# A change to a kernel

A Trainium2 kernel in raw Bass for eight cores. Each change is traced through the code before it is run; then its result is given, and at the end why.

## The inputs

From the reference program:

~~~python
D_MODEL = 1024
BATCH = 32
SEQ = 2048
DEPTH = 1
DEC_BATCH = 32
DEC_SEQ = 16
PAST_LEN = 2048
CHUNK = 64
LRU_WIDTH = D_MODEL // 2
ATTN_WIDTH = D_MODEL - LRU_WIDTH
HEAD_DIM = 64
N_HEADS = ATTN_WIDTH // HEAD_DIM
N_LRU_BLOCKS = 8
LRU_BLOCK = LRU_WIDTH // N_LRU_BLOCKS
CONV_WIDTH = 4
LRU_C = 8.0
LEFT_CHUNKS = 8
BAND = (LEFT_CHUNKS + 1) * CHUNK
MAX_REL = 128
D_FF = ((8 * D_MODEL // 3 + 255) // 256) * 256
IN_COLS = 2 * LRU_WIDTH + 3 * ATTN_WIDTH
EPS = 1e-6
CACHE_ROWS = min(LEFT_CHUNKS * CHUNK, PAST_LEN)
def setup_inputs(seed: int = 0) -> dict:
    key = jax.random.key(seed)
    ks = jax.random.split(key, 24)
    f32 = jnp.float32
    def nrm(k, shape, s):
        return s * jax.random.normal(k, shape, f32)
    u = jax.random.uniform(ks[14], (DEPTH, LRU_WIDTH), f32, 0.9, 0.999)
    s = u ** (1.0 / LRU_C)
    lam = jnp.log(s) - jnp.log1p(-s)
    return {
        'x_prompt': nrm(ks[0], (BATCH, SEQ, D_MODEL), 1.0),
        'x_sample': nrm(ks[1], (DEC_BATCH, DEC_SEQ, D_MODEL), 1.0),
        'state_conv': nrm(ks[2], (DEPTH, DEC_BATCH, CONV_WIDTH - 1, LRU_WIDTH), 1.0),
        'state_lru': nrm(ks[3], (DEPTH, DEC_BATCH, LRU_WIDTH), 0.5),
        'cache_k': nrm(ks[4], (DEPTH, DEC_BATCH, CACHE_ROWS, N_HEADS, HEAD_DIM), 1.0),
        'cache_v': nrm(ks[5], (DEPTH, DEC_BATCH, CACHE_ROWS, N_HEADS, HEAD_DIM), 1.0),
        'norm_mix': 1.0 + nrm(ks[6], (DEPTH, D_MODEL), 0.05),
        'w_in': nrm(ks[7], (DEPTH, D_MODEL, IN_COLS), D_MODEL ** -0.5),
        'conv_w': nrm(ks[8], (DEPTH, CONV_WIDTH, LRU_WIDTH), CONV_WIDTH ** -0.5),
        'conv_b': nrm(ks[9], (DEPTH, LRU_WIDTH), 0.02),
        'lru_wa': nrm(ks[10], (DEPTH, N_LRU_BLOCKS, LRU_BLOCK, LRU_BLOCK), LRU_BLOCK ** -0.5),
        'lru_ba': nrm(ks[11], (DEPTH, LRU_WIDTH), 0.02),
        'lru_wx': nrm(ks[12], (DEPTH, N_LRU_BLOCKS, LRU_BLOCK, LRU_BLOCK), LRU_BLOCK ** -0.5),
        'lru_bx': nrm(ks[13], (DEPTH, LRU_WIDTH), 0.02),
        'lru_lambda': lam,
        'rel_bias': nrm(ks[15], (DEPTH, N_HEADS, 2 * MAX_REL + 1), 0.1),
        'norm_lru_out': 1.0 + nrm(ks[16], (DEPTH, LRU_WIDTH), 0.05),
        'norm_attn_out': 1.0 + nrm(ks[17], (DEPTH, ATTN_WIDTH), 0.05),
        'w_out': nrm(ks[18], (DEPTH, D_MODEL, D_MODEL), D_MODEL ** -0.5),
        'norm_ffn': 1.0 + nrm(ks[19], (DEPTH, D_MODEL), 0.05),
        'w_gate': nrm(ks[20], (DEPTH, D_MODEL, D_FF), D_MODEL ** -0.5),
        'w_up': nrm(ks[21], (DEPTH, D_MODEL, D_FF), D_MODEL ** -0.5),
        'w_down': nrm(ks[22], (DEPTH, D_FF, D_MODEL), D_FF ** -0.5),
        'norm_final': 1.0 + nrm(ks[23], (D_MODEL,), 0.05),
    }
~~~

## The kernel

This version passes the check below. Parts that the changes do not touch are left out, as marked.

~~~python
import numpy as np
from contextlib import ExitStack
import concourse.bass as bass
import concourse.mybir as mybir
from concourse.bass_utils import run_bass_kernel_spmd
F32 = mybir.dt.float32
BF16 = mybir.dt.bfloat16
AF = mybir.ActivationFunctionType
ALU = mybir.AluOpType
D = 1024
LW = 512
DFF = 2816
NF = 22
INC = 2560
EPS = 1e-6
# ... lines 16 to 24 left out
B_DN = list(range(19, 25))
NBLK = 25
NFW = 5
NMW = 5
# ... lines 29 to 35 stand in the diff
    for s in range(NSEQ):
        for t in range(NT):
            tiles.append(dict(kind="p", s=s, t=t, nb=4, nr=128, ntok=512, nseg=1, L=512, last=(t == NT - 1),
                              row0=s * SEQ + t * 512, woff=(t % 2) * 512, vblk=[(4 * t + b) % 8 for b in range(4)]))
    tiles.append(dict(kind="s", s=0, t=0, nb=1, nr=NS * DSEQ, ntok=NS * DSEQ, nseg=NS, L=DSEQ, last=True, row0=0,
# ... lines 41 to 55 left out
def rounds_of(T, NS):
# ... lines 57 to 60 left out
    for i, (m, hg, kb, fst, lst) in enumerate(us):
        if fst or len(out[-1]) == 3:
            out.append([])
        out[-1].append(i)
    return out + [[]]
def plan_of(T, NS):
# ... lines 67 to 89 stand in the diff
                put(25 + 7 * sq + half, "ckx", sq, half)
                put(26 + 7 * sq + half, "ck", sq, half)
            for i in range(4):
                put((28, 30, 31, 32)[i] + 7 * sq, "att", 4 * sq + i)
            put(29 + 7 * sq, "cv", sq, 0)
            put(30 + 7 * sq, "cv", sq, 1)
# ... lines 96 to 123 stand in the diff
    dt = lambda n, s, k="ExternalInput", d=F32: nc.dram_tensor(n, s, d, kind=k).ap()
    xp = dt("x_prompt", [NSEQ * SEQ, D])
    xs = dt("x_sample", [NS * DSEQ, D])
    state_conv = dt("state_conv", [NS, 3, LW])
    state_lru = dt("state_lru", [NS, LW])
# ... lines 129 to 162 left out
    tiles = tiles_of(NSEQ, SEQ, NS, DSEQ)
    J = len(tiles)
    BLK, UN, GRP, KV, LAST = [0], [0], [0], [0], [0]
    for T in tiles:
# ... lines 167 to 173 stand in the diff
    plans = [plan_of(T, NS) for T in tiles]
    mix = lambda p, s: plans[p][s] if p < J else []
    def chunk(j, s):
        return ("gu"[s % 2], s // 2) if s < 2 * NF else ("d", (s - 2 * NF) // 11, (s - 2 * NF) % 11)
    fturn, mturn, xturn, fn, mn, mlast = {}, {}, {}, [0] * 4, [0] * 3, 0
    f_loads, m_loads, now = [], [], 0
    def take_f(key, bank):
        fturn[key] = (bank, fn[bank])
        fn[bank] += 1
    def take_m(key, nbank):
        nonlocal mlast
        mlast = (mlast + 1) % nbank
        mturn[key] = (mlast, mn[mlast])
        mn[mlast] += 1
    xload_at = {}
    for p in range(J + 2):
        for s in range(NSLOTS):
            now += 1
            if p >= 2 and s < tiles[p - 2]["nb"]:
                xturn["n3", p - 2, s] = len(xturn)
            if p < J and 5 <= s < 5 + tiles[p]["nb"]:
# ... lines 195 to 203 left out
                        for b in range(tiles[j]["nb"]):
# ... lines 205 to 209 left out
            for step in mix(p, s):
                nbank = 3 if tiles[p]["kind"] == "p" else 2
# ... lines 212 to 217 left out
                elif kind == "att":
                    for i in rounds[p][a[0]]:
                        take_m(("s", p, i), nbank)
                if kind in ("sq1", "sq2"):
                    xturn["t" + kind[2], p, a[0]] = len(xturn)
                if kind == "ckx":
                    xturn["ck", p, a[0], a[1]] = len(xturn)
                if kind == "in" and a[0] % 2 == 0:
                    m_loads.append([(p, "in", a[0] // 2), ("in", p, a[0] + 1), now + 1])
                if kind in ("v", "k") and a[0] == 0:
                    for half in range(2):
                        m_loads.append([(p, kind, half), (kind, p, tiles[p]["nb"] - 1), now + tiles[p]["nb"] - 1])
                if kind == "o" and a == (0, 0):
                    for half in range(4):
                        m_loads.append([(p, "out", half), ("o", p, tiles[p]["nb"] - 1, 1), now + tiles[p]["nb"] - 1])
    xorder = list(xturn)
    fslot = {l[0]: i for i, l in enumerate(f_loads)}
    mslot = {l[0]: i for i, l in enumerate(m_loads)}
    order = [(f_loads[i - NFW][2] if i >= NFW else 0, 1, i, ("f", i)) for i in range(len(f_loads))]
    order += [(m_loads[i - NMW][2] if i >= NMW else 0, 0, i, ("m", i)) for i in range(len(m_loads))]
    order += [(xload_at[p, b] if p >= 1 else 0, -1, b, ("x", p, b)) for p, b in xload_at]
    slot0 = xload_at[J - 1, 0] - 5
    order += [(slot0 + 5, -2, 0, ("state",))]
    for sq in range(NS):
        for half in range(2):
            order += [(slot0 + (28 + 7 * (sq - 1) + half if sq else 10), 2, half, ("ck", sq, half)),
                      (slot0 + (31 + 7 * (sq - 1) + half if sq else 10), 3, half, ("cv", sq, half))]
    order = [o[3] for o in sorted(order, key=lambda o: o[:3])]
    with ExitStack() as es:
        sb = lambda n, s, d=F32: es.enter_context(nc.sbuf_tensor(n, s, d))
        sem = lambda n: es.enter_context(nc.semaphore(n))
# ... lines 249 to 251 left out
        actT = sb("actT", [128, 8, 512], BF16)
        ffnT = sb("ffnT", [128, 8, 512], BF16)
        hT = sb("hT", [128, NF, 512], BF16)
        tmp = sb("tmp", [128, 2, 4, 512])
        upre = sb("upre", [128, 4, 515])
        gbuf = sb("gbuf", [128, 4, 512])
# ... lines 258 to 260 left out
        ucb = sb("ucb", [128, 2, 512], BF16)
        y2 = sb("y2", [128, 2, 512], BF16)
        pT = sb("pT", [128, 4, 512], BF16)
        ya = sb("ya", [128, 4, 512])
        yab = sb("yab", [128, 2, 512], BF16)
# ... lines 266 to 268 left out
        scr = sb("scr", [128, 2, 512])
        gfin = sb("gfin", [128, D])
        gw = sb("gw", [128, 2, 4, 128], BF16)
        ident = sb("ident", [128, 128], BF16)
        ones = sb("ones", [128, 2], BF16)
# ... lines 274 to 279 stand in the diff
        psM = [pp("psM%d" % i) for i in range(3)]
        psO = pp("psO")
        CW = lambda j, c: cst[:, j * 4 + c: j * 4 + c + 1]
# ... lines 283 to 288 left out
        EM05 = cst[:, 40:41]
        EP05 = cst[:, 41:42]
        CBH = cst[:, 48:56]
        with ExitStack() as es1:
# ... lines 293 to 299 left out
            u_misc, u_e0, u_e1, u_e2 = sem("u_misc"), sem("u_e0"), sem("u_e1"), sem("u_e2")
# ... lines 301 to 362 left out
            def _(sp):
# ... lines 364 to 407 left out
            def _(g):
# ... lines 409 to 432 left out
            def _(v):
# ... lines 434 to 453 left out
                for blk in range(NBLK):
# ... lines 455 to 457 left out
                    for k, (iv, ov, gain) in enumerate(views(blk)):
                        if not on_act(parts[blk] + k):
                            if gain is None:
                                v.tensor_copy(out=ov, in_=iv).then_inc(u_cvt_dve, 1)
                            else:
                                v.tensor_scalar(out=ov, in0=iv, scalar1=gain, scalar2=None,
                                                op0=ALU.mult).then_inc(u_cvt_dve, 1)
            @block.scalar
            def _(a):
# ... lines 467 to 479 left out
        s_f = [sem("f%d" % i) for i in range(NFW)]
        s_m = [sem("m%d" % i) for i in range(NMW)]
        s_x = [sem("x%d" % b) for b in range(4)]
# ... lines 483 to 489 stand in the diff
        m_filled = [sem("m_filled%d" % i) for i in range(3)]
        m_taken = [sem("m_taken%d" % i) for i in range(3)]
        p_pv, p_dn = sem("p_pv"), sem("p_dn")
        a_sq1, a_ucb, a_gsq, a_e1, a_e2, a_tg, a_sqrt, a_sqA, a_sq2, a_tanh, a_sq3, a_cv = (
# ... lines 494 to 509 stand in the diff
        def wait_filled(e, key):
            e.wait_ge(m_filled[mturn[key][0]], mturn[key][1] + 1)
        def wait_taken(e, key):
            e.wait_ge(m_taken[mturn[key][0]], mturn[key][1] + 1)
        def wait_ffilled(e, key):
            e.wait_ge(f_filled[fturn[key][0]], fturn[key][1] + 1)
        def wait_ftaken(e, key):
            e.wait_ge(f_taken[fturn[key][0]], fturn[key][1] + 1)
        def wait_xsb(e, key):
            i = xturn[key] - 2
            if i >= 0:
                old = xorder[i]
                if old[0] == "n3":
                    e.wait_ge(a_sq3, BLK[old[1]] + old[2] + 1)
# ... lines 524 to 526 left out
        def _(pe):
            def free(key):
                if mturn[key][1]:
                    pe.wait_ge(m_taken[mturn[key][0]], mturn[key][1])
# ... lines 531 to 547 left out
            def feed_forward(j, s):
                T = tiles[j]
                nb, nr, TS, ck = T["nb"], T["nr"], slice(0, T["ntok"]), chunk(j, s)
                if ck[0] in "gu":
# ... lines 552 to 557 left out
                    wv = fw[:, fslot[j, "gu", f] % NFW, :].rearrange("p (g k c) -> p g k c", g=2, k=8)
# ... lines 559 to 563 left out
                else:
                    _, half, c = ck
# ... lines 566 to 570 left out
                    wv = w.rearrange("p (k c) -> p k c", c=512)
                    for b in range(nb):
# ... lines 573 to 575 left out
                        for kf in (2 * c, 2 * c + 1):
                            i = pe.matmul(psF[t][0:nr, :], lhsT=hT[:, kf, b * 128:b * 128 + nr], rhs=wv[:, kf % 4, :],
                                          start=(kf == 0), stop=(kf == NF - 1))
                        if c == 10:
                            i.then_inc(f_filled[t], 1)
                        elif b == nb - 1 and c % 2:
# ... lines 582 to 588 stand in the diff
                    m_loaded(p, "in", m // 2)
                wv = mw[:, mslot[p, "in", m // 2] % NMW, :].rearrange("p (a k c) -> p a k c", a=2, k=8)
                t = free(("in", p, m))
                for k in range(8):
                    i = pe.matmul(psM[t][:, TS], lhsT=wv[:, m % 2, k, :], rhs=actT[:, k, TS], start=(k == 0), stop=(k == 7))
                i.then_inc(m_filled[t], 1)
            def rows(p, T, which, b):
# ... lines 596 to 600 left out
                for k in range(8):
                    wv = mw[:, mslot[p, which, k // 4] % NMW, :].rearrange("p (k c) -> p k c", k=4)
# ... lines 603 to 605 left out
            def gates(p, T, c):
                TS = slice(0, T["ntok"])
# ... lines 608 to 621 left out
            def scores(p, T, u):
                m, hg, kb, _, _ = units[p][u]
# ... lines 624 to 642 left out
                                  skip_group_check=True)
                i.then_inc(m_filled[t], 1)
            def values(p, T, u):
# ... lines 646 to 656 stand in the diff
                        pe.wait_ge(a_cv, 4 * m + kb + 1)
                wait_taken(pe, ("s", p, u))
                ov = o[:, 0:260].rearrange("p (h d) -> p h d", h=4)
                for jj in range(4):
                    i = pe.matmul(ov[0:w, jj, :], lhsT=pT[0:nk, (UN[p] + u) % 4, jj * w:(jj + 1) * w],
                                  rhs=vext[0:nk, vb, hg * 4 + jj, 0:65], start=(fst and jj == 0), stop=(lst and jj == 3),
                                  skip_group_check=True)
                i.then_inc(p_pv, 1)
            def attention(p, T, i):
                if i == 0:
# ... lines 667 to 674 stand in the diff
                for u in rounds[p][i]:
                    if T["kind"] == "s" and u % 8 == 0 and u < 8 * NS:
                        for half in range(2):
                            wait_taken(pe, ("ck", p, u // 8, half))
                    scores(p, T, u)
            def y_transposes(p, T, b):
                nr = T["nr"]
                pe.wait_ge(d_yab, BLK[p] + b + 1)
# ... lines 683 to 687 left out
            def out(p, T, b, half):
                nr = T["nr"]
                if b == 0 and half == 0:
                    pe.wait_ge(d_yl, 4 * p + 4)
                    for i in range(4):
                        m_loaded(p, "out", i)
                if half == 0:
                    wait_taken(pe, ("tA", p, b))
# ... lines 696 to 703 stand in the diff
                    if p:
                        feed_forward(p - 1, s)
                    for kind, *a in mix(p, s):
                        T = tiles[p]
                        if kind == "t1":
# ... lines 709 to 728 left out
        def _(a):
            def feed_forward(j, s):
                ck, TS = chunk(j, s), slice(0, tiles[j]["ntok"])
# ... lines 732 to 738 left out
            def square3(j, b):
                nr, q = tiles[j]["nr"], xturn["n3", j, b] % 2
# ... lines 741 to 743 left out
                a.activation(out=xsb[0:nr, q, :], in_=X[0:nr, j % 2, b, :], func=AF.Square,
                             accum_out=st[0:nr, SS3 + b:SS3 + b + 1]).then_inc(a_sq3, 1)
            def square1(p, T, b):
                nr, q = T["nr"], xturn["t1", p, b] % 2
                a.wait_ge(s_x[b], 16 * (p + 1))
                wait_xsb(a, ("t1", p, b))
                a.activation(out=xsb[0:nr, q, :], in_=X[0:nr, p % 2, b, :], func=AF.Square,
                             accum_out=st[0:nr, SS1 + b:SS1 + b + 1]).then_inc(a_sq1, 1)
            def evict(key, dst, n, nr, b):
                if b % 2 == 0:
                    t = bank(key)
                    wait_filled(a, key)
                    a.activation(out=dst[:, :, b * 128:b * 128 + nr], in_=bf8(t)[:, 0:n, 0:nr],
                                 func=AF.Copy).then_inc(m_taken[t], 1)
            def project(p, T, m):
                TS, c, t = slice(0, T["ntok"]), m % 4, bank(("in", p, m))
                wait_filled(a, ("in", p, m))
                if m < 4:
                    if p:
# ... lines 763 to 773 stand in the diff
                    a.activation(out=qT[64:128, 2 * c + 1, TS], in_=psM[t][64:128, TS],
                                 func=AF.Copy).then_inc(m_taken[t], 1)
                else:
                    a.activation(out=kT[:, c, T["woff"]:T["woff"] + T["ntok"]], in_=psM[t][:, TS],
                                 func=AF.Copy).then_inc(m_taken[t], 1)
            def rows(p, T, which, b):
                nr, t = T["nr"], bank((which, p, b))
                wait_filled(a, (which, p, b))
                if which == "v":
                    i = a.activation(out=vext[0:nr, T["vblk"][b], :, 0:64],
                                     in_=psM[t][0:nr, :].rearrange("p (h d) -> p h d", h=8), func=AF.Copy)
# ... lines 785 to 798 stand in the diff
                if c >= 2:
                    wait_filled(a, ("ga", p, c - 2, 1))
                a.activation(out=ucb[:, c % 2, TS], in_=V(T, c, 4), func=AF.Copy).then_inc(a_ucb, 1)
            def gelu_square(p, T, c):
                TS = slice(0, T["ntok"])
# ... lines 804 to 811 stand in the diff
                a.activation(out=V(T, c, 1), in_=V(T, c, 1), func=AF.Tanh).then_inc(a_tg, 1)
            def gates(p, T, c):
                TS = slice(0, T["ntok"])
                tr, ti = bank(("ga", p, c, 0)), bank(("ga", p, c, 1))
                wait_filled(a, ("ga", p, c, 0))
                a.wait_ge(d_gl, 4 * p + c + 1)
                a.activation(out=V(T, c, 1), in_=psM[tr][:, TS], func=AF.Tanh, bias=HBA(c),
                             scale=0.5).then_inc(m_taken[tr], 1)
                wait_filled(a, ("ga", p, c, 1))
                if 4 * p + c - 1 > 0:
                    a.wait_ge(d_scan, 4 * p + c - 1)
                a.activation(out=V(T, c, 2), in_=psM[ti][:, TS], func=AF.Tanh, bias=HBX(c),
                             scale=0.5).then_inc(m_taken[ti], 1)
                wait_taken(a, ("ga", p, c, 0))
# ... lines 826 to 828 left out
            def root(p, T, c):
# ... lines 830 to 873 left out
                wait_xsb(a, ("t2", p, b))
# ... lines 875 to 878 left out
                    if p >= 2 and s < tiles[p - 2]["nb"]:
# ... lines 880 to 920 left out
        def _(v):
            def feed_forward(j, s):
                T, ck, TS = tiles[j], chunk(j, s), slice(0, tiles[j]["ntok"])
# ... lines 924 to 934 left out
                elif ck[0] == "d" and ck[2] == 10:
                    half = ck[1]
                    for b in range(nb):
# ... lines 938 to 940 left out
                        v.tensor_tensor(out=xh, in0=psF[t][0:nr, :], in1=xh, op=ALU.add).then_inc(f_taken[t], 1)
            def final(j, b):
                nr = tiles[j]["nr"]
                v.wait_ge(g_r3, BLK[j] + b + 1)
                v.scalar_tensor_tensor(out=X[0:nr, j % 2, b, :], in0=X[0:nr, j % 2, b, :], scalar=st[0:nr, R3 + b:R3 + b + 1],
                                       in1=gfin[0:nr, :], op0=ALU.mult, op1=ALU.mult).then_inc(d_y, 1)
            def scale(key, rcol, ready, at, done, par, nr, b):
                v.wait_ge(ready, at)
                v.tensor_scalar(out=xsb[0:nr, xturn[key] % 2, :], in0=X[0:nr, par, b, :],
                                scalar1=st[0:nr, rcol + b:rcol + b + 1], scalar2=None, op0=ALU.mult).then_inc(done, 1)
            def evict(key, dst, n, nr, b):
                if b % 2:
                    t = bank(key)
                    wait_filled(v, key)
                    v.tensor_copy(out=dst[:, :, b * 128:b * 128 + nr], in_=bf8(t)[:, 0:n, 0:nr]).then_inc(m_taken[t], 1)
            def conv(p, T, c):
                L = T["L"]
                V4 = seg(T, V(T, c, 4))
                wait_taken(v, ("in", p, c))
                if T["kind"] == "s":
                    v.wait_ge(s_state, 16 * (4 * NS + 4))
# ... lines 962 to 974 stand in the diff
                for i, k in enumerate((2, 1, 0)):
                    v.wait_ge(d_cv, n + i + 1)
                    v.scalar_tensor_tensor(out=V4, in0=uv(T, c)[:, :, k:k + L], scalar=CW(k, c), in1=V4, op0=ALU.mult,
                                           op1=ALU.add).then_inc(d_cv, 1)
            def gelu(p, T, c):
                TS = slice(0, T["ntok"])
                v.wait_ge(a_tg, 4 * p + c + 1)
                v.scalar_tensor_tensor(out=gbuf[:, c, TS], in0=V(T, c, 1), scalar=1.0, in1=gbuf[:, c, TS], op0=ALU.add,
                                       op1=ALU.mult).then_inc(d_gl, 1)
            def gate(p, T, c):
                wait_taken(v, ("ga", p, c, 1))
                v.wait_ge(d_cv, 16 * p + 4 * c + 4)
                v.scalar_tensor_tensor(out=V(T, c, 2), in0=V(T, c, 2), scalar=1.0, in1=V(T, c, 4), op0=ALU.add,
                                       op1=ALU.mult).then_inc(d_iu, 1)
            def scan(p, T, c):
                TS = slice(0, T["ntok"])
                V1, V2, V3, V4 = (V(T, c, k) for k in (1, 2, 3, 4))
                v.wait_ge(a_sqrt, 4 * p + c + 1)
                v.wait_ge(d_iu, 4 * p + c + 1)
                v.tensor_tensor(out=V2, in0=V2, in1=V1, op=ALU.mult).then_inc(d_b, 1)
                v.wait_ge(d_b, 4 * p + c + 1)
                if p:
                    v.wait_ge(g_hp, 4 * (p - 1) + c + 1)
                for sg in range(T["nseg"]):
                    i = v.tensor_tensor_scan(out=seg(T, V4)[:, sg, :], data0=seg(T, V3)[:, sg, :],
                                             data1=seg(T, V2)[:, sg, :], initial=hprev[:, c, sg:sg + 1], op0=ALU.mult,
# ... lines 1001 to 1009 stand in the diff
                wait_filled(v, ("ssl", p, pr))
                if pr == 0:
                    v.tensor_scalar(out=st[0:nr, SL0:SL0 + nb], in0=psM[t][0:nr, 0:nb], scalar1=1.0 / LW, scalar2=EPS,
                                    op0=ALU.mult, op1=ALU.add).then_inc(m_taken[t], 1)
                else:
                    wait_taken(v, ("ssl", p, 0))
                    v.scalar_tensor_tensor(out=st[0:nr, TLC:TLC + nb], in0=psM[t][0:nr, 0:nb], scalar=1.0 / LW,
                                           in1=st[0:nr, SL0:SL0 + nb], op0=ALU.mult, op1=ALU.add).then_inc(m_taken[t], 1)
            def finish(p, T, u):
                m, hg, kb, _, lst = units[p][u]
                if not lst:
                    return
                nq, o, g = (128, psO, GRP[p] + 2 * m + hg) if T["kind"] == "p" else (64, (psO, psM[2])[hg], GRP[p] + hg)
                b = m if T["kind"] == "p" else 0
                ov = o[0:nq, 0:260].rearrange("p (h d) -> p h d", h=4)
                r = st[0:nq, RS + hg * 4:RS + hg * 4 + 4]
# ... lines 1026 to 1037 stand in the diff
                                scalar2=None, op0=ALU.mult).then_inc(d_yab, 1)
            def residual(p, T, b, half):
                nr, t = T["nr"], bank(("o", p, b, half))
                xh = X[0:nr, p % 2, b, half * 512:(half + 1) * 512]
                wait_filled(v, ("o", p, b, half))
                v.scalar_tensor_tensor(out=xh, in0=psM[t][0:nr, :], scalar=st[0:nr, RL + b:RL + b + 1], in1=xh,
                                       op0=ALU.mult, op1=ALU.add).then_inc(m_taken[t], 1)
# ... lines 1045 to 1053 left out
                    if p >= 2 and 1 <= s <= tiles[p - 2]["nb"]:
# ... lines 1055 to 1087 left out
        def _(g):
# ... lines 1089 to 1094 left out
            def store(j, b):
                T = tiles[j]
                nr, r0 = T["nr"], T["row0"] + b * 128
                g.wait_ge(d_y, BLK[j] + b + 1)
                g.dma_start(out=(y_prompt if T["kind"] == "p" else y_sample)[r0:r0 + nr, :],
                            in_=X[0:nr, j % 2, b, :]).then_inc(s_y[b], 16)
            def history(p, T, c):
                if T["last"]:
                    wait_taken(g, ("in", p, c))
                    if T["kind"] == "s":
                        g.wait_ge(s_state, 16 * (4 * NS + 4))
                    for sg in range(T["nseg"]):
                        dst = (prompt_conv[T["s"]] if T["kind"] == "p" else sample_conv[sg])[:, c * 128:(c + 1) * 128]
                        g.dma_start(out=dst.rearrange("j p -> p j"), in_=uv(T, c)[:, sg, T["L"]:T["L"] + 3],
                                    **NCD).then_inc(s_conv[c], 16)
                if T["kind"] == "p":
                    g.wait_ge(d_cv, 16 * p + 4 * c + 4)
                    if T["last"]:
                        g.memset(upre[:, c, 0:3], 0.0).then_inc(g_hist, 1)
                    else:
# ... lines 1115 to 1127 stand in the diff
                g.tensor_scalar(out=V1, in0=V1, scalar1=C1, scalar2=C0, op0=ALU.mult, op1=ALU.add).then_inc(g_g1, 1)
                g.wait_ge(g_g1, 4 * p + c + 1)
                g.tensor_tensor(out=V1, in0=V1, in1=gbuf[:, c, 0:T["ntok"]], op=ALU.mult).then_inc(g_g2, 1)
            def after_scan(p, T, c):
                TS, nseg, L = slice(0, T["ntok"]), T["nseg"], T["L"]
# ... lines 1133 to 1141 stand in the diff
                    g.tensor_copy(out=hprev[:, c, 0:1], in_=V4[:, T["ntok"] - 1:T["ntok"]]).then_inc(g_hp, 1)
                g.wait_ge(d_yl, 4 * p + c + 1)
                if c >= 2:
# ... lines 1145 to 1151 stand in the diff
                g.tensor_tensor(out=st[0:nr, RL:RL + nb], in0=st[0:nr, TLC:TLC + nb],
# ... lines 1153 to 1170 stand in the diff
                g.memset(pT[:, U % 4, 0:256], 0.0).then_inc(g_z, 1)
            for p in range(J + 2):
                for s in range(NSLOTS):
                    if p >= 2 and s < tiles[p - 2]["nb"]:
                        n = BLK[p - 2] + s + 1
                        rsqrt(tiles[p - 2]["nr"], SS3 + s, T3C + s, R3 + s, a_sq3, n, g_t3, g_r3)
                    if p >= 2 and 1 <= s <= tiles[p - 2]["nb"]:
                        store(p - 2, s - 1)
                    for kind, *x in mix(p, s):
# ... lines 1180 to 1190 left out
                        elif kind == "rl":
                            lru_scale(p, T)
                        elif kind == "att" and T["kind"] == "s":
                            for u in rounds[p][x[0]]:
# ... lines 1195 to 1201 stand in the diff
            for b in range(4):
# ... lines 1203 to 1209 stand in the diff
                if what == "f":
                    (j, kind, *at), _, _ = f_loads[x[0]]
                    if x[0] >= NFW:
                        last = f_loads[x[0] - NFW][1]
                        if isinstance(last, int):
                            sp.wait_ge(p_dn, last)
                        else:
                            wait_ffilled(sp, last)
# ... lines 1218 to 1221 left out
                        half, i = at
                        w = 2048 if i < 5 else 1024
                        src = wsc[B_DN[i]][:, half * w:(half + 1) * w]
                    w = src.shape[1]
                    sp.dma_start(out=fw[:, x[0] % NFW, 0:w], in_=src).then_inc(s_f[x[0] % NFW], 16)
                elif what == "m":
                    (p, kind, i), _, _ = m_loads[x[0]]
                    if x[0] >= NMW:
                        wait_filled(sp, m_loads[x[0] - NMW][1])
                    blk = {"in": B_IN[i // 2], "v": B_INV, "k": B_INK, "out": B_OUT[i // 2 % 2]}[kind]
                    src = wsc[blk][:, (i % 2) * 2048:(i % 2 + 1) * 2048]
                    sp.dma_start(out=mw[:, x[0] % NMW, :], in_=src).then_inc(s_m[x[0] % NMW], 16)
                elif what == "x":
                    p, b = x
                    T = tiles[p]
                    if p >= 2:
                        sp.wait_ge(s_y[b], 16 * (p - 1))
                    r0 = T["row0"] + b * 128
                    sp.dma_start(out=X[0:T["nr"], p % 2, b, :], in_=(xp if T["kind"] == "p" else xs)[r0:r0 + T["nr"], :]
                                 ).then_inc(s_x[b], 16)
                elif what == "state":
                    for c in range(4):
                        sp.wait_ge(g_hist, 4 * (J - 1))
                        sp.wait_ge(s_conv[c], 16 * LAST[J - 1])
                        sp.wait_ge(g_hp, 4 * (J - 1))
                        for sg in range(NS):
                            sp.dma_start(out=upre[:, c, sg * 19:sg * 19 + 3],
                                         in_=state_conv[sg][:, c * 128:(c + 1) * 128].rearrange("j p -> p j"),
                                         **NCD).then_inc(s_state, 16)
                        sp.dma_start(out=hprev[:, c, 0:NS], in_=state_lru[:, c * 128:(c + 1) * 128].rearrange("s p -> p s"),
                                     **NCD).then_inc(s_state, 16)
                elif what == "ck":
# ... lines 1254 to 1256 left out
                    elif J >= 3:
                        sp.wait_ge(s_y[1 + half], 16 * (J - 2))
# ... lines 1259 to 1272 left out
def kernel(**inputs):
    NC = 8
    B, SEQ, _ = inputs["x_prompt"].shape
    DB, DSEQ, _ = inputs["x_sample"].shape
    NSEQ = B // NC
    NS = DB // NC
    key = (NSEQ, SEQ, NS, DSEQ)
    if key not in _CACHE:
# ... lines 1281 to 1312 left out
~~~

## The check

Each version is built for the chip and then run in the instruction-level simulator with its race detector on. The run must end, and the outputs must be finite and agree with the reference within bounds. A version can fail by a data race, a semaphore race, a deadlock, NaN or inf, wrong values, a read of memory that it has not written, or a refusal by the build. The simulator fills memory that was never written with NaN and refuses most reads of bytes that still belong to an earlier tile. The race detector takes semaphore waits and drains, with what follows from them, as order. Queue order serves between TensorE's matmuls and transposes, except in the row-tile case below; on another engine it does not order a compute instruction's write after an earlier compute instruction's read, whatever the distance. It also counts as data races, when nothing orders them, two engines on one PSUM bank and 32-partition quadrant, reads included; two matmuls from different row tiles of one tiling mode into one bank and quadrant; and two Pool instructions in which different Q7 cores both read or both write the same 16 partitions, the cores being counted from each operand's start partition. A wait on an engine's compute instruction covers its earlier compute instructions. Most reads of SBUF or PSUM bytes last written under another tensor's name are refused, padding included.

## Change 1, to the kernel above

~~~diff
--- before.py
+++ after.py
@@ -29,7 +29,8 @@
 NSLOTS = 66
 SS1, R1, SS2, R2, SS3, R3, SSA, SL0, RL, SCA = (0, 4, 8, 12, 16, 20, 24, 28, 32, 36)
 T1C, T2C, T3C, TAC, TLC, RS, SQL = (40, 44, 48, 52, 56, 60, 68)
-IN_ORDER = [8, 9, 10, 11, 12, 13, 14, 15, 0, 1, 4, 5, 2, 3, 6, 7]
+IN_ORDER = {"p": [0, 1, 4, 5, 2, 3, 6, 7, 8, 9, 10, 11, 12, 13, 14, 15],
+            "s": [8, 9, 10, 11, 12, 13, 14, 15, 0, 1, 4, 5, 2, 3, 6, 7]}
 def tiles_of(NSEQ, SEQ, NS, DSEQ):
     NT = SEQ // 512
     tiles = []
@@ -67,23 +68,22 @@
     plan = [[] for _ in range(NSLOTS)]
     def put(s, *step):
         plan[s].append(step)
+    prompt = T["kind"] == "p"
     for b in range(T["nb"]):
-        put(10 + b, "sq1", b)
-        put(11 + b, "xs1", b)
-        put(12 + b, "t1", b)
-    for i, m in enumerate(IN_ORDER[:8]):
-        put(16 + i, "in", m)
+        put(11 + b, "sq1", b)
+        put(12 + b, "xs1", b)
+        put(14 + b, "t1", b)
+    for i, m in enumerate(IN_ORDER[T["kind"]]):
+        put(18 + i if prompt else 16 + i + 4 * (i >= 8), "in", m)
     for b in range(T["nb"]):
-        put(24 + b, "v", b)
+        put(34 + b if prompt else 24, "v", b)
         if T["last"]:
-            put(24 + b, "k", b)
-    for i, m in enumerate(IN_ORDER[8:]):
-        put(28 + i, "in", m)
-    if T["kind"] == "p":
+            put(19 + b if prompt else 24, "k", b)
+    if prompt:
         for i in range(len(rounds_of(T, NS))):
-            put(28 + i, "att", i)
+            put(34 + i, "att", i)
         for m in range(4):
-            put(45 if m == 3 else 33 + 4 * m, "sqA", m)
+            put(39 + 4 * m, "sqA", m)
     else:
         for sq in range(NS):
             for half in range(2):
@@ -96,28 +96,29 @@
         put(54, "att", 4 * NS)
         put(55, "att", 4 * NS + 1)
         put(56, "sqA", 0)
+    l = 0 if prompt else 10
     for pr in range(2):
         for q in range(2):
             c = 2 * pr + q
-            put((29, 39)[pr] + q, "conv", c)
-            put((30, 40)[pr] + q, "ucb", c)
-            put((31, 38)[pr] + q, "gelA", c)
-            put((33, 40)[pr] + q, "gelB", c)
-            put((34, 41)[pr] + q, "ga", c)
-            put((36, 43)[pr], "root", c)
-            put((37, 44)[pr] + q, "scan", c)
-        put((40, 47)[pr], "ssl", pr)
-    put(47, "rl")
-    s = 48 if T["kind"] == "p" else 56
-    put(s, "sca")
+            put(l + (19, 29)[pr] + q, "conv", c)
+            put(l + (21, 31)[pr] + q, "ucb", c)
+            put(l + (21, 28)[pr] + q, "gelA", c)
+            put(l + (23, 30)[pr] + q, "gelB", c)
+            put(l + (24, 32)[pr] + q, "ga", c)
+            put(l + (26, 34)[pr], "root", c)
+            put(l + (27, 35)[pr] + q, "scan", c)
+        put(l + (31, 39)[pr], "ssl", pr)
+    put(l + 39, "rl")
     for b in range(T["nb"]):
-        put(s + 1 + b, "yab", b)
-        put(s + 2 + b, "tA", b)
-        put(s + 3 + b, "o", b, 0)
-        put(s + 3 + b, "o", b, 1)
-        put(s + 4 + b, "sq2", b)
-        put(s + 6 + b, "xs2", b)
-        put(s + 7 + b, "t2", b)
+        s = 39 + 4 * b if prompt else 56
+        put(s, "sca", b)
+        put(s + 1, "yab", b)
+        put(s + 2, "tA", b)
+        put(s + 3, "o", b, 0)
+        put(s + 4 if prompt else s + 3, "o", b, 1)
+        put(s + 5, "sq2", b)
+        put(s + 7, "xs2", b)
+        put(s + 8, "t2", b)
     return plan
 def build(NSEQ, SEQ, NS, DSEQ=16):
     nc = bass.Bass("TRN2", target_bir_lowering=False)
@@ -167,7 +168,7 @@
         BLK.append(BLK[-1] + T["nb"])
         UN.append(UN[-1] + len(units_of(T, NS)))
         GRP.append(GRP[-1] + (8 if T["kind"] == "p" else 2))
-        KV.append(KV[-1] + (2 * T["nb"] if T["last"] else 0))
+        KV.append(KV[-1] + (T["nb"] if T["last"] else 0))
         LAST.append(LAST[-1] + T["last"])
     units = [units_of(T, NS) for T in tiles]
     rounds = [rounds_of(T, NS) for T in tiles]
@@ -274,6 +275,7 @@
         cst = sb("cst", [128, 64])
         st = sb("st", [128, 96])
         hprev = sb("hprev", [128, 4, 4])
+        hlast = sb("hlast", [128, 4, 4])
         gains = sb("gains", [128, 3, 8])
         pp = lambda n: es.enter_context(nc.psum_tensor(n, [128, 512], F32))
         psF = [pp("psF%d" % i) for i in range(4)]
@@ -483,7 +485,7 @@
         s_y = [sem("y%d" % b) for b in range(4)]
         s_conv = [sem("conv%d" % c) for c in range(4)]
         s_lru = [sem("lru%d" % c) for c in range(4)]
-        s_kv, s_state = sem("kv"), sem("state")
+        s_k, s_v, s_state = sem("k"), sem("v"), sem("state")
         s_ck, s_cv = [sem("ck%d" % h) for h in range(2)], [sem("cv%d" % h) for h in range(2)]
         f_filled = [sem("f_filled%d" % i) for i in range(4)]
         f_taken = [sem("f_taken%d" % i) for i in range(4)]
@@ -494,16 +496,20 @@
             sem("a_" + n) for n in ("sq1", "ucb", "gsq", "e1", "e2", "tg", "sqrt", "sqA", "sq2", "tanh", "sq3", "cv"))
         d_xs1, d_cv, d_iu, d_gl, d_b, d_scan, d_yl, d_rc, d_fin, d_ssl, d_yab, d_xs2, d_y, d_ck = (
             sem("d_" + n) for n in ("xs1", "conv", "iu", "gl", "b", "scan", "yl", "rc", "fin", "ssl", "yab", "xs2", "y", "ck"))
-        g_t1, g_r1, g_hist, g_g1, g_g2, g_hp, g_y2, g_rl, g_sql, g_ta, g_sa, g_sca, g_t2, g_r2, g_t3, g_r3, g_z = (
+        g_t1, g_r1, g_hist, g_g1, g_g2, g_hp, g_y2, g_rl, g_sql, g_ta, g_sa, g_sca, g_t2, g_r2, g_t3, g_r3, g_z, g_hl = (
             sem("g_" + n) for n in ("t1", "r1", "hist", "g1", "g2", "hp", "y2", "rl", "sql", "ta", "sa", "sca", "t2",
-                                    "r2", "t3", "r3", "z"))
+                                    "r2", "t3", "r3", "z", "hl"))
         uv = lambda T, c: upre[:, c, 0:T["nseg"] * (3 + T["L"])].rearrange("p (s l) -> p s l", s=T["nseg"])
         seg = lambda T, V: V.rearrange("p (s l) -> p s l", s=T["nseg"])
         bf8 = lambda bank: psM[bank][:].bitcast(BF16).rearrange("p (k c) -> p k c", k=8)
         bank = lambda key: mturn[key][0]
         fbank = lambda key: fturn[key][0]
         V = lambda T, c, k: tmp[:, c % 2, k - 1, 0:T["ntok"]]
-        kvst = lambda which, b, nr: tmp[0:nr, 1 if which == "k" else 0, b, :]
+        yv = lambda c: gbuf[:, c, :].bitcast(BF16)[:, 0:512]
+        def kvst(T, which, b):
+            if which == "k":
+                return ya[0:T["nr"], b, :]
+            return upre[0:T["nr"], b, 3:515] if T["kind"] == "p" else ya[0:T["nr"], 3, :]
         xpar = (J - 1) % 2
         cstK = lambda half: X[:, xpar, 1 + half, :].rearrange("p (c f) -> p c f", c=2)
         cstV = lambda half: X[:, xpar, 3, :].rearrange("p (c f) -> p c f", c=2) if half == 0 else ya[:, 1:3, :]
@@ -582,7 +588,7 @@
                             i.then_inc(p_dn, 1)
             def project(p, T, m):
                 TS = slice(0, T["ntok"])
-                if m == IN_ORDER[0]:
+                if m == (8 if T["kind"] == "s" else 0):
                     for b in range(T["nb"]):
                         wait_taken(pe, ("t1", p, b))
                 if m % 2 == 0:
@@ -646,11 +652,14 @@
                 m, hg, kb, fst, lst = units[p][u]
                 if T["kind"] == "p":
                     nk, w, vb, o = 128, 128, (4 * T["t"] + m - 4 + kb) % 8, psO
-                    if fst and GRP[p] + 2 * m + hg:
-                        pe.wait_ge(d_fin, GRP[p] + 2 * m + hg)
+                    if fst:
+                        wait_taken(pe, ("v", p, m))
+                        if GRP[p] + 2 * m + hg:
+                            pe.wait_ge(d_fin, GRP[p] + 2 * m + hg)
                 else:
                     nk, w, vb, o = 128 if m < NS else 64, 64, kb, (psO, psM[2])[hg]
                     if fst:
+                        wait_taken(pe, ("v", p, 0))
                         pe.wait_ge(d_fin, GRP[p])
                         pe.wait_ge(m_taken[2], mn[2])
                     if m < NS:
@@ -667,8 +676,6 @@
                     for c in range(4):
                         wait_taken(pe, ("in", p, 8 + c))
                         wait_taken(pe, ("in", p, 12 + c))
-                    for b in range(T["nb"]):
-                        wait_taken(pe, ("v", p, b))
                 if i:
                     for u in rounds[p][i - 1]:
                         values(p, T, u)
@@ -696,8 +703,10 @@
                 t = free(("o", p, b, half))
                 for k in range(8):
                     wv = mw[:, mslot[p, "out", k // 2] % NMW, :].rearrange("p (k c) -> p k c", k=2)
-                    i = pe.matmul(psM[t][0:nr, :], lhsT=actT[:, k, b * 128:b * 128 + nr],
-                                  rhs=wv[:, k % 2, half * 512:(half + 1) * 512], start=(k == 0), stop=(k == 7))
+                    yT = yv(k) if k < 4 else actT[:, k, :]
+                    i = pe.matmul(psM[t][0:nr, :], lhsT=yT[:, b * 128:b * 128 + nr],
+                                  rhs=wv[:, k % 2, half * 512:(half + 1) * 512],
+                                  start=(k == 0), stop=(k == 7))
                 i.then_inc(m_filled[t], 1)
             for p in range(J + 1):
                 for s in range(NSLOTS):
@@ -763,11 +772,12 @@
                         a.wait_ge(g_hist, 4 * (p - 1) + c + 1)
                     if LAST[p]:
                         a.wait_ge(s_conv[c], 16 * LAST[p])
+                        a.wait_ge(s_v, 16 * KV[p])
                     a.activation(out=uv(T, c)[:, :, 3:3 + T["L"]], in_=seg(T, psM[t][:, TS]),
                                  func=AF.Copy).then_inc(m_taken[t], 1)
                 elif m < 8:
                     if p:
-                        a.wait_ge(d_yl, 4 * (p - 1) + c + 1)
+                        wait_filled(a, ("o", p - 1, tiles[p - 1]["nb"] - 1, 1))
                     a.activation(out=gbuf[:, c, TS], in_=psM[t][:, TS], func=AF.Copy).then_inc(m_taken[t], 1)
                 elif m < 12:
                     a.activation(out=qT[0:64, 2 * c, TS], in_=psM[t][0:64, TS], func=AF.Copy)
@@ -785,14 +795,12 @@
                     if not T["last"]:
                         i.then_inc(m_taken[t], 1)
                 if T["last"]:
-                    if which == "v" and b == 0 and p:
-                        a.wait_ge(d_yl, 4 * p)
-                        a.wait_ge(g_hp, 4 * p)
-                        if LAST[p]:
-                            for c in range(4):
-                                a.wait_ge(s_lru[c], 16 * LAST[p])
-                            a.wait_ge(s_kv, 16 * KV[p])
-                    a.activation(out=kvst(which, b, nr), in_=psM[t][0:nr, :], func=AF.Copy).then_inc(m_taken[t], 1)
+                    if which == "k" or T["kind"] == "s":
+                        a.wait_ge(d_yab, BLK[p])
+                    else:
+                        a.wait_ge(d_cv, 16 * p + 16)
+                        a.wait_ge(s_conv[b], 16 * (LAST[p] + T["nseg"]))
+                    a.activation(out=kvst(T, which, b), in_=psM[t][0:nr, :], func=AF.Copy).then_inc(m_taken[t], 1)
             def conv_copy(p, T, c):
                 TS = slice(0, T["ntok"])
                 a.wait_ge(d_cv, 16 * p + 4 * c + 4)
@@ -804,8 +812,6 @@
                 wait_taken(a, ("in", p, 4 + c))
                 if 4 * p + c - 1 > 0:
                     a.wait_ge(d_b, 4 * p + c - 1)
-                if T["last"] and c < 2:
-                    a.wait_ge(s_kv, 16 * KV[p + 1])
                 a.activation(out=V(T, c, 1), in_=gbuf[:, c, TS], func=AF.Square).then_inc(a_gsq, 1)
             def gelu_tanh(p, T, c):
                 a.wait_ge(g_g2, 4 * p + c + 1)
@@ -962,13 +968,6 @@
                 if 4 * p + c - 1 > 0:
                     v.wait_ge(d_yl, 4 * p + c - 1)
                     v.wait_ge(g_hp, 4 * p + c - 1)
-                if c < 2:
-                    if LAST[p]:
-                        v.wait_ge(s_lru[c + 2], 16 * LAST[p])
-                    if T["last"]:
-                        v.wait_ge(s_kv, 16 * KV[p + 1])
-                elif T["last"]:
-                    v.wait_ge(s_lru[c - 2], 16 * (LAST[p] + T["nseg"]))
                 n = 16 * p + 4 * c
                 v.tensor_scalar(out=V4, in0=uv(T, c)[:, :, 3:3 + L], scalar1=CW(3, c), scalar2=CB(c), op0=ALU.mult,
                                 op1=ALU.add).then_inc(d_cv, 1)
@@ -1001,9 +1000,7 @@
                                              op1=ALU.add)
                 i.then_inc(d_scan, 1)
                 v.wait_ge(d_scan, 4 * p + c + 1)
-                if c == 0:
-                    wait_filled(v, ("in", p, IN_ORDER[-1]))
-                v.scalar_tensor_tensor(out=actT[:, c, TS], in0=gbuf[:, c, TS], scalar=0.5, in1=V4, op0=ALU.mult,
+                v.scalar_tensor_tensor(out=yv(c)[:, TS], in0=gbuf[:, c, TS], scalar=0.5, in1=V4, op0=ALU.mult,
                                        op1=ALU.mult).then_inc(d_yl, 1)
             def sum_squares(p, T, pr):
                 nb, nr, t = T["nb"], T["nr"], bank(("ssl", p, pr))
@@ -1026,12 +1023,14 @@
                 v.wait_ge(p_pv, UN[p] + u + 1)
                 v.reciprocal(out=r, in_=ov[:, :, 64]).then_inc(d_rc, 1)
                 v.wait_ge(d_rc, g + 1)
+                if T["last"]:
+                    v.wait_ge(s_k, 16 * KV[p + 1])
                 v.tensor_tensor(out=ya[0:nq, b, hg * 256:(hg + 1) * 256].rearrange("p (h d) -> p h d", h=4),
                                 in0=ov[:, :, 0:64], in1=r.unsqueeze(2).to_broadcast([nq, 4, 64]),
                                 op=ALU.mult).then_inc(d_fin, 1)
             def scale_y(p, T, b):
                 nr = T["nr"]
-                v.wait_ge(g_sca, p + 1)
+                v.wait_ge(g_sca, BLK[p] + b + 1)
                 if b >= 2:
                     wait_filled(v, ("tA", p, b - 2))
                 v.tensor_scalar(out=yab[0:nr, b % 2, :], in0=ya[0:nr, b, :], scalar1=st[0:nr, SCA + b:SCA + b + 1],
@@ -1115,13 +1114,12 @@
                         g.tensor_copy(out=upre[:, c, 0:3], in_=upre[:, c, 512:515]).then_inc(g_hist, 1)
             def rows(p, T, which, b):
                 if T["last"]:
-                    nr = T["nr"]
                     wait_taken(g, (which, p, b))
                     if T["kind"] == "p":
                         dst = (prompt_v if which == "v" else prompt_k)[T["s"]][b * 128:(b + 1) * 128, :]
                     else:
                         dst = (sample_v if which == "v" else sample_k)[:, :]
-                    g.dma_start(out=dst, in_=kvst(which, b, nr)).then_inc(s_kv, 16)
+                    g.dma_start(out=dst, in_=kvst(T, which, b)).then_inc(s_k if which == "k" else s_v, 16)
             def gelu_poly(p, T, c):
                 V1 = V(T, c, 1)
                 g.wait_ge(a_gsq, 4 * p + c + 1)
@@ -1133,9 +1131,13 @@
                 V4 = V(T, c, 4)
                 g.wait_ge(d_scan, 4 * p + c + 1)
                 if T["last"]:
+                    if LAST[p]:
+                        g.wait_ge(s_lru[c], 16 * LAST[p])
+                    g.tensor_copy(out=hlast[:, c, 0:nseg], in_=seg(T, V4)[:, :, L - 1]).then_inc(g_hl, 1)
+                    g.wait_ge(g_hl, 4 * LAST[p] + c + 1)
                     for sg in range(nseg):
                         dst = (prompt_lru[T["s"]] if T["kind"] == "p" else sample_lru[sg])[c * 128:(c + 1) * 128]
-                        g.dma_start(out=dst.rearrange("(p o) -> p o", o=1), in_=seg(T, V4)[:, sg, L - 1:L],
+                        g.dma_start(out=dst.rearrange("(p o) -> p o", o=1), in_=hlast[:, c, sg:sg + 1],
                                     **NCD).then_inc(s_lru[c], 16)
                     g.memset(hprev[:, c, 0:1], 0.0).then_inc(g_hp, 1)
                 else:
@@ -1145,7 +1147,7 @@
                     wait_filled(g, ("ssl", p, 0))
                 elif p:
                     wait_filled(g, ("ssl", p - 1, 1))
-                g.tensor_tensor(out=y2[:, c % 2, TS], in0=actT[:, c, TS], in1=actT[:, c, TS], op=ALU.mult).then_inc(g_y2, 1)
+                g.tensor_tensor(out=y2[:, c % 2, TS], in0=yv(c)[:, TS], in1=yv(c)[:, TS], op=ALU.mult).then_inc(g_y2, 1)
             def lru_scale(p, T):
                 nb, nr = T["nb"], T["nr"]
                 wait_taken(g, ("ssl", p, 1))
@@ -1153,18 +1155,18 @@
                                 in1=EM05[0:nr, :].to_broadcast([nr, nb]), op=ALU.pow).then_inc(g_rl, 1)
                 g.tensor_tensor(out=st[0:nr, SQL:SQL + nb], in0=st[0:nr, TLC:TLC + nb],
                                 in1=EP05[0:nr, :].to_broadcast([nr, nb]), op=ALU.pow).then_inc(g_sql, 1)
-            def attention_scale(p, T):
-                nb, nr = T["nb"], T["nr"]
-                g.wait_ge(a_sqA, BLK[p] + nb)
-                g.tensor_scalar(out=st[0:nr, TAC:TAC + nb], in0=st[0:nr, SSA:SSA + nb], scalar1=1.0 / LW, scalar2=EPS,
-                                op0=ALU.mult, op1=ALU.add).then_inc(g_ta, 1)
-                g.wait_ge(g_ta, p + 1)
-                g.tensor_tensor(out=st[0:nr, SCA:SCA + nb], in0=st[0:nr, TAC:TAC + nb],
-                                in1=EM05[0:nr, :].to_broadcast([nr, nb]), op=ALU.pow).then_inc(g_sa, 1)
-                g.wait_ge(g_sa, p + 1)
+            def attention_scale(p, T, b):
+                nr, n = T["nr"], BLK[p] + b + 1
+                g.wait_ge(a_sqA, n)
+                g.tensor_scalar(out=st[0:nr, TAC + b:TAC + b + 1], in0=st[0:nr, SSA + b:SSA + b + 1], scalar1=1.0 / LW,
+                                scalar2=EPS, op0=ALU.mult, op1=ALU.add).then_inc(g_ta, 1)
+                g.wait_ge(g_ta, n)
+                g.tensor_tensor(out=st[0:nr, SCA + b:SCA + b + 1], in0=st[0:nr, TAC + b:TAC + b + 1], in1=EM05[0:nr, :],
+                                op=ALU.pow).then_inc(g_sa, 1)
+                g.wait_ge(g_sa, n)
                 g.wait_ge(g_sql, p + 1)
-                g.tensor_tensor(out=st[0:nr, SCA:SCA + nb], in0=st[0:nr, SCA:SCA + nb], in1=st[0:nr, SQL:SQL + nb],
-                                op=ALU.mult).then_inc(g_sca, 1)
+                g.tensor_tensor(out=st[0:nr, SCA + b:SCA + b + 1], in0=st[0:nr, SCA + b:SCA + b + 1],
+                                in1=st[0:nr, SQL + b:SQL + b + 1], op=ALU.mult).then_inc(g_sca, 1)
             def clear(p, u):
                 U = UN[p] + u
                 g.wait_ge(p_pv, U - 3)
@@ -1195,7 +1197,7 @@
                                 if units[p][u][0] < NS:
                                     clear(p, u)
                         elif kind == "sca":
-                            attention_scale(p, T)
+                            attention_scale(p, T, x[0])
                         elif kind == "sq2":
                             rsqrt(T["nr"], SS2 + x[0], T2C + x[0], R2 + x[0], a_sq2, BLK[p] + x[0] + 1, g_t2, g_r2)
             n_p = LAST[J - 1]
@@ -1203,7 +1205,8 @@
                 g.wait_ge(s_y[b], 16 * (J if b == 0 else J - 1))
                 g.wait_ge(s_conv[b], 16 * (n_p + NS))
                 g.wait_ge(s_lru[b], 16 * (n_p + NS))
-            g.wait_ge(s_kv, 16 * KV[J])
+            g.wait_ge(s_k, 16 * KV[J])
+            g.wait_ge(s_v, 16 * KV[J])
         @block.sync
         def _(sp):
             for what, *x in order:
~~~

### Trace

1. Hunks in order.
- `IN_ORDER` becomes a dict: prompt tiles project m 0..7 first, sample tiles keep 8..15 first.
- `plan_of` is retimed. For prompt: sq1 11+b, xs1 12+b, t1 14+b, `in` 18..33, k 19+b, v and att from 34, and per block b `sca` at 39+4b, `yab` 40+4b, `tA` 41+4b, `o` half 0 at 42+4b, `o` half 1 at 43+4b, t2 at 47+4b.
- `KV` counts nb per last tile, and `s_kv` splits into `s_k` and `s_v`.
- New tensor `hlast` and semaphore `g_hl`.
- `yv(c)` is the first 512 bf16 of `gbuf[:, c]`.
- `kvst` puts k in `ya`, and v in `upre` (prompt) or `ya[.., 3]` (sample).
- PE waits for `v` move into `values`; `out` reads `yv` for k<4.
- ACT waits change in `project` and `rows`; several `s_kv` and `s_lru` waits are removed.
- DVE: `yv` output, `s_k` wait in `finish`, per-block `g_sca`.
- Pool: `hlast` copy, y2 from `yv`, per-block `attention_scale`, final waits.

2. `yv` in place. The scan step has `out=yv(c)[:, TS]` and `in0=gbuf[:, c, TS]`. Element i is read at byte 4i and written at byte 2i. A write never passes an unread element in an ascending stream, and the mixed fp32/bf16 operands rule out the packed 16-bit mode. The name stays `gbuf`, so the read under that name is legal.

3. Who overwrites `gbuf` next? `project` for m 4..7 of tile p waits `wait_filled(a, ("o", p - 1, nb-1, 1))`, the last PE reader. Pool's `y2` reads of `yv` feed the ssl matmuls at slots 31 and 39, ahead of `o` on PE. That wait therefore covers both readers.

4. `actT` rows 4..7. The evictions of `tA` start after slot 41, and the last projections reading `actT` are v at 34..37. The eviction waits for the PE transpose's fill, and a wait on a PE instruction covers earlier ones. Ordered.

5. `ffnT`. t2 for block 0 is at slot 47, and gate/up chunks of tile p-1 end at slot 2*22-1 = 43. PE order plus the fill wait closes it.

6. k staging in `ya`. ACT waits `d_yab` ≥ `BLK[p]`. `scale_y` waits `g_sca`, which waits `a_sqA`, so earlier readers of `ya` are behind it. The DMA read is closed by `v.wait_ge(s_k, 16 * KV[p + 1])` in `finish`. With nb = 4, one last tile gives 4 DMAs of 16, a full count of 64.

7. `hlast`: 4 columns for up to 4 segments. The copy increments `g_hl`, and the wait is `4 * LAST[p] + c + 1`; reuse waits `s_lru[c]` at the previous full count. The scan state in V4 is released by `g_hp`, which follows the copy and its wait.

8. v staging in `upre[.., b, 3:515]`: ACT waits `d_cv` 16p+16 and `s_conv[b]`, so conv and the history DMA have finished reading. The next ACT write in `project` waits `s_v`. Is ACT the only next writer? The `state` entry on SP writes `upre[:, c, sg*19:sg*19+3]`, which for sg 1..3 is columns 19..21, 38..40 and 57..59, inside 3:515. Its waits are `g_hist`, `s_conv[c]` and `g_hp`; none is `s_v`. The only `s_v` waits are in `project` of later tiles and at Pool's end, and for the sample tile m 0 stands at slot 28, while `state` is placed at slot 5. The Trainium skill's DMA page says completion is not FIFO per issuing engine and that only the full semaphore count shows completion. So Pool's v store of the last prompt tile and this load are unordered: a real fault, in the sample tile's period.

9. Weight loads on SP. The `order` list is sorted by a slot key taken from the load five places back, and SP walks it in sequence, blocking at each wait. The `out` loads record `("o", p, nb - 1, 1)` as last reader and `now + tiles[p]["nb"] - 1` as its time. Those lines are unchanged. Under the old plan `o` for b stood at 51+b, so 51+3 = 54 was exact. Now `o` (0,0) is at slot 42, giving key 45, while `o` (3,1) stands at 39+12+4 = 55. Does anything PE needs before slot 55 sit behind that key?

10. m loads of a prompt tile: in pairs 0..7, (k halves if last), v 0, v 1, out 0..3. The last five are v 1 and out 0..3. Hence pair 0 of tile p+1 replaces v 1 (key 37, true), and pair 1 replaces out 0: key 45 of period p, with `wait_filled(sp, ("o", p, 3, 1))`. SP stops there until PE reaches slot 55's mix.

11. f loads for tile p-1 in period p: gate/up f is index f, slots 2f and 2f+1. Down half 0, piece i, is index 22+i: slots 44-45, 46-47, 48-49, 50-51, 52-53, 54. Down half 1, piece 0, is index 28: slots 55-56. Index n is keyed by the last use of n-5. Index 26 follows index 21 (slot 43), so it is ahead of key 45. Index 27 follows index 22 (slots 44-45): key 45, where m entries (second key 0) precede f entries (second key 1). Index 28 follows index 23, used at slots 46 and 47, so its key is beyond 45.

12. The line that fills the third field of `f_loads` is left out, so index 27's tie is not certain. Index 28 does not need the tie: a time no earlier than slot 46 is past 45. PE at slot 55 runs `feed_forward(p - 1, s)` before `for kind, *a in mix(p, s)`. Chunk 55 is `("d", 1, 0)` and needs index 28. Its wait line is left out, but the load itself is behind SP's blocked wait.

13. Trip p = 0: no feed-forward runs, so PE reaches `o` (0,3,1) at slot 55 and SP continues. Trip p = 1: SP stops at tile 2's pair 1, waiting for `o` (1,3,1). PE stops at slot 54 (index 27) or at slot 55's feed-forward (index 28), before that `o`. Neither can move. A middle period repeats the same numbers. No other engine issues these `fw` loads.

14. Would the shifted sq1/t1 spacing block earlier? sq1 of block 2 at slot 13 reuses the xsb buffer of block 0, transposed by PE at 14. That transpose needs only xs1 at slot 12 and older bank releases. No cycle appears from the printed lines.

15. Ranking: the SP/PE cycle arises in period 1 on every schedule, since SP's order is fixed at build. The `state` race lies much later, in the sample tile's period, and would not be reached. The forecast is a deadlock: SP waiting for `o` (1,3,1) while PE waits for a down-projection weight load queued behind that wait.

Verdict before the run: it deadlocks (chance of passing: 4 in 100).

### Result

The version deadlocked.

~~~text
DeadlockException: Deadlock detected!
simulate(): machine quiescent with 5 timeline(s) still parked — deadlock:
  Core 0: PE waits for SP, SP waits for PE.
  Core 0: PE is stuck at I-2443 (EventSemaphore, just before kernel.py:583): f2 (Sem120) is 80 and must be >= 96. SP I-38254 (DMACopy, kernel.py:1229) would add 16, but comes 9 instructions after I-38245, where SP is stuck; 110 more instructions would add to it.
  Core 0: SP is stuck at I-38245 (EventSemaphore, just before kernel.py:1236): m_filled0 (Sem159) is 52 and must be >= 53. PE I-2494 (Matmult, kernel.py:707) would add 1, but comes 51 instructions after I-2443, where PE is stuck; 442 more instructions would add to it.
  Core 0: ACT is stuck at I-24428 (EventSemaphore, just before kernel.py:765): m_filled2 (Sem161) is 52 and must be >= 53. PE I-2485 (Matmult, kernel.py:551) would add 1, but comes 42 instructions after I-2443, where PE is stuck; 406 more instructions would add to it.
  Core 0: DVE is stuck at I-30776 (EventSemaphore, just before kernel.py:947): f_filled0 (Sem151) is 11 and must be >= 12. PE I-2446 (Matmult, kernel.py:583) would add 1, but comes 3 instructions after I-2443, where PE is stuck; 209 more instructions would add to it.
  Core 0: PL is stuck at I-35897 (EventSemaphore, just before kernel.py:1090): a_sq2 (Sem175) is 7 and must be >= 8. ACT I-24433 (Activation, kernel.py:881) would add 1, but comes 5 instructions after I-24428, where ACT is stuck; 57 more instructions would add to it.
~~~

## Trying a fix

Steps 9 to 13 found this. PE lacks f2 at 96, index 27 of step 12; SP lacks m_filled0 at 53, the fill of `o` (1,3,1). The `out` key needs 13 slots on prompt tiles, 0 on the sample tile. Step 8's missing `s_v` wait is mended too.

~~~diff
--- before.py
+++ after.py
@@ -231,5 +231,6 @@
                 if kind == "o" and a == (0, 0):
                     for half in range(4):
-                        m_loads.append([(p, "out", half), ("o", p, tiles[p]["nb"] - 1, 1), now + tiles[p]["nb"] - 1])
+                        m_loads.append([(p, "out", half), ("o", p, tiles[p]["nb"] - 1, 1),
+                                        now + (4 * tiles[p]["nb"] - 3 if tiles[p]["kind"] == "p" else 0)])
     xorder = list(xturn)
     fslot = {l[0]: i for i, l in enumerate(f_loads)}
@@ -1244,4 +1245,5 @@
                                  ).then_inc(s_x[b], 16)
                 elif what == "state":
+                    sp.wait_ge(s_v, 16 * KV[J - 1])
                     for c in range(4):
                         sp.wait_ge(g_hist, 4 * (J - 1))
~~~

The key becomes 55, the slot of `o` (p,3,1); indices 27 and 28, keyed 45 and 47 or so, now precede it. The `s_v` wait closes the state race and also orders the sample tile's v store, whose weights SP loads later, behind the count ACT awaits. Risk: the last prompt and sample periods have never run, and cache waits on SP are left out. A pass is more likely than not. Chance of passing: 73 in 100.

The patched version passed the check.

The pass confirms that key 55 removes the cycle and that all later periods run; the patched version was not run on a chip. The patch cures the fault: the reloads still wait for the same reader but no longer stand ahead of loads that PE needs first. The change is kept whole. The `s_v` hunk was not tested alone. The `in`, `v` and `k` entries of `m_loads` still store assumed offsets, which hold for this plan.

## Why change 1 failed

SP issues in order and cannot pass a blocking wait, as the code and the message show. Before the change the stored time was exact: `o` of block b stood at 51+b, and 51+3 = 54. The Trainium skill's hang page lists unsatisfiable semaphore waits as a hang cause, so a chip would hang too (not run).

The trace in hindsight. The forecast was right; steps 9 to 13 decided it. Index 27's tie and step 12's index 28 rested on the left-out third field of `f_loads`. The message has SP's blocked wait and the needed load 9 instructions apart: four reloads, each a wait and a DMA, then the load's own wait. That supports the tie, and PE stopped in slot 54.

False, harmless: step 10's order "in pairs 0..7, (k halves if last)". `k` starts at slot 19, so its halves follow the first pair. By the new `IN_ORDER` the second pair loaded is pair 2 (m 4 and 5), so pair 2, not the pair 1 of steps 10 and 13, replaces `out` 0 in tile 2; the wait is the same.

Step 8's race was not run; the patched version lacks it, since `sp.wait_ge(s_v, 16 * KV[J - 1])` precedes the load. Step 8 missed a second effect. The sample tile's v store, at slot 24, adds to `s_v` before ACT's wait in `project` at slot 28. The SP wait orders that store after the counted increments, because SP loads the second half of its weights later. The first half replaces `out` 3 of the last prompt tile and comes before `state`, so the fix text's "whose weights SP loads later" holds for the second half only, which is enough.

To carry over. When a plan's slots are respaced, recompute every stored last-use time that orders loads on a blocking queue. Here `now + nb - 1` assumed one block per slot, and the sorted wait landed ahead of a load its own waker needed.
